# A change to a kernel

A Trainium2 kernel in raw Bass. Each change is traced through the code before it is run; then its result is given, and at the end why.

## The inputs

From the reference program:

~~~python
D_MODEL = 1024
BATCH = 1
SEQ = 256
DEPTH = 2
HEAD_DIM_ATTN = 64
N_HEADS_SB = 8
N_HEADS_DIL = 8
WIDTH_SB = N_HEADS_SB * HEAD_DIM_ATTN
WIDTH_DIL = N_HEADS_DIL * HEAD_DIM_ATTN
ATTN_WIDTH = WIDTH_SB + WIDTH_DIL
DIL_CONFIGS = ((128, 1), (512, 4), (2048, 16))
Q_BLOCK = 128
NUM_BUCKETS = 32
MAX_DISTANCE = 2048
N_HEADS_MLSTM = 8
HEAD_DIM_MLSTM = D_MODEL // N_HEADS_MLSTM
MLSTM_WIDTH = N_HEADS_MLSTM * HEAD_DIM_MLSTM
MLSTM_CHUNK = 128
CONV_WIDTH = 4
FORGET_BIAS_LO = 3.0
FORGET_BIAS_HI = 6.0
D_FF = 2816
N_EVEN = (DEPTH + 1) // 2
N_ODD = DEPTH // 2
EPS = 1e-6
N_EVEN_2 = (DEPTH + 1) // 2
N_ODD_2 = DEPTH // 2
HEAD_DIM = 64
NEG = -1e30
BIG = 1e30
NORM_EPS = 1e-6
N_BUCKETS = 32
MAX_DISTANCE_2 = 1024
N_BIAS_HEADS = 8
NSA_HEADS = 8
NSA_KV_HEADS = 2
NSA_GROUP = NSA_HEADS // NSA_KV_HEADS
CMP_LEN = 32
CMP_STRIDE = 16
CMP_HIDDEN = 256
SLC_BLOCK = 64
SLC_TOPN = 16
NSA_WINDOW = 512
NSA_QBLOCK = 128
MOBA_HEADS = 8
MOBA_BLOCK = 256
MOBA_TOPK = 3
MLA_HEADS = 4
def setup_inputs(seed=0):
    out = dict(first_inputs(seed))
    for name, value in second_inputs(seed + 1).items():
        if name != "x":
            out[name + "_2"] = value
    return out
def setup_inputs(seed=0):
    import zlib
    import numpy as np
    out = dict(_drawn_inputs(seed))
    spreads = {}
    factors = {'mlstm_head_g': 3.473,
     'rel_table_2': 3.129,
     'final_norm_2': 8.362,
     'norm_mix_2': 8.0,
     'norm_ffn_2': 3.498,
     'nsa_pos_k_2': 8.0,
     'nsa_pos_v_2': 8.0,
     'nsa_ck_w1_2': 4.53,
     'nsa_ck_w2_2': 5.074,
     'mla_q_norm_2': 8.0,
     'mla_kv_norm_2': 8.0,
     'mla_w_q_up_2': 3.111,
     'swa_sinks_2': 46.57}
    for name, (base, spread) in spreads.items():
        noise = np.random.default_rng([zlib.crc32(name.encode()), seed]).standard_normal(out[name].shape)
        drawn = base * np.exp(spread * noise) if base else spread * noise
        out[name] = jnp.asarray(drawn.astype(out[name].dtype))
    for name, factor in factors.items():
        out[name] = (out[name] * factor).astype(out[name].dtype)
    return out
~~~

## The kernel

This version passes the check below. Parts that the changes do not touch are left out, as marked.

~~~python
import math
from contextlib import ExitStack
import numpy as np
import concourse.bass as bass
from concourse import mybir
F32 = mybir.dt.float32
F32R = mybir.dt.float32r
ALU = mybir.AluOpType
ACT = mybir.ActivationFunctionType
AX = mybir.AxisListType
P = 128
T = 256
# ... lines 13 to 27 left out
PARTS = 3
LOOP = 6
GAINBUFS = 4
SLOT = 2048
# ... lines 32 to 87 left out
def build(nc, I, out):
    ctx = ExitStack()
    with ctx:
# ... lines 91 to 112 left out
        rw_high = sb("router_high", [P, P], F32R)
        rw_low = sb("router_low", [P, P], F32R)
        stat = sb("stat", [P, 8])
        psum = ctx.enter_context(nc.psum_tensor("psum", [P, 8, 512], F32))
        wh = [sb(f"wh{i}", [P, SLOT], F32R) for i in range(PARTS - 1)]
        wl = [sb(f"wl{i}", [P, SLOT], F32R) for i in range(PARTS - 1)]
        wh.append(nc.alloc_sbuf_tensor_at("wh2", [P, SLOT], F32R, offset=wide_addr))
# ... lines 120 to 124 left out
        piece_used = sem("piece_used")
        freed = sem("slot_freed")
        high = sem("high")
# ... lines 128 to 193 left out
        def moe_chunk(which, layer, c, i):
            e = c // EC if i is None else i + c // EC
# ... lines 196 to 206 left out
        def parts(n, shape):
            k, w = shape
            return [b[n % PARTS][:, 0:k * w].rearrange("p (k w) -> p k w", k=k) for b in (wh, wl)]
# ... lines 210 to 312 left out
        PADDED = [name for name in SOFT if SOFT[name]["pad"] is not None]
        at, steps = 0, 0
        for spec in SOFT.values():
            spec["head0"], spec["step0"], spec["steps"] = at, steps, 3 if spec["pad"] is None else 5
            at, steps = at + spec["heads"], steps + spec["heads"] * spec["steps"]
        STAGES = []
        stream = []
        def add(name, *args, gains=0, pieces=()):
            STAGES.append((name, args, gains))
# ... lines 322 to 326 left out
        for layer in range(2):
# ... lines 328 to 331 left out
            add("ffn", FC, False, pieces=[("ffn", (layer, 0), FC)])
# ... lines 333 to 347 left out
            add("ffn", FC, False, pieces=[("ffn", (layer, 1), FC)])
            add("residual", "norm", 0.5, gains=1)
        for layer in range(2):
# ... lines 351 to 370 left out
            add("ffn", E * EC, True, pieces=[("moe", (layer, 0), E * EC)])
# ... lines 372 to 374 left out
        for name, _, _ in STAGES:
# ... lines 376 to 385 left out
        assert len(GAINS) == sum(s[2] for s in STAGES)
# ... lines 387 to 390 left out
        JOINED = [s > 0 and (name, STAGES[s - 1][0]) in (("norm", "residual"), ("final", "residual"),
                                                         ("turn", "norm"), ("soft", "soft"), ("ffn", "router"),
                                                         ("ffn", "setup"),
                                                         ("residual", "ffn"), ("residual", "outproj"))
                  for s, (name, _, _) in enumerate(STAGES)] + [False]
        CROSSED = [3 * (s - sum(JOINED[1:s + 1])) for s in range(len(STAGES) + 1)]
# ... lines 397 to 402 left out
        def _(sp):
            def load(n, src, shape, i=None):
                if i is not None:
                    sp.wait_ge(freed, i * LOOP + (n - RING + 1))
                elif n >= RING:
# ... lines 408 to 427 left out
            for kind, what, more in stream:
# ... lines 429 to 431 left out
                elif kind == "ffn":
                    chunked(n, lambda which, c, i: ffn_chunk(which, *what, c if i is None else i * 2 + c), more)
# ... lines 434 to 438 left out
        def _(pool):
# ... lines 440 to 502 left out
            for s, (name, args, used) in enumerate(STAGES):
# ... lines 504 to 529 left out
                if name == "ffn" and INSTANCE[s] in ADA_TURNS:
# ... lines 531 to 537 left out
                for _ in range(used):
# ... lines 539 to 544 left out
        for name, args, _ in STAGES:
            PIECE0.append(n_piece)
            SQ0.append(n_sq)
            n_piece += (3 * args[0] if name == "ffn" else len(PROJ[args[0]]) if name == "project"
                        else SLOTS.get(name, 0))
            n_sq += 2 if name in ("norm", "final") or (name == "residual" and args[0] == "norm") else 0
        SPLIT0 = [PIECE0[s] - sum(SLOTS.get(n, 0) for n, _, _ in STAGES[:s] if n != "outproj")
                  for s in range(len(STAGES))]
        SPREAD0 = [sum(a[0] in ("ada", "gate") for n, a, _ in STAGES[:s] if n in ("norm", "residual"))
                   for s in range(len(STAGES))]
        def early(s):
            if s < len(STAGES) and STAGES[s][0] == "outproj":
                return [GU] * max(0, 2 - PIECE0[s] % PARTS)
            if s >= len(STAGES) or STAGES[s][0] not in ("ffn", "project"):
                return []
            if STAGES[s][0] == "ffn":
                return [GU] * (3 if STAGES[s][1][1] else 2)
            return [(KT, n) for n in WIDTHS[STAGES[s][1][0]][0:2]]
        def early_lows(s):
            return 1 if STAGES[s - 1][0] == "turn" else len(early(s))
        def ran(s, *names):
            return sum(n in names for n, _, _ in STAGES[:s])
        def wait_tile(eng, s, t):
            if t == 0:
                eng.wait_ge(tile_done, ran(s, "residual") + 1)
            else:
                eng.wait_ge(piece_used, PIECE0[s])
        def k_gate(s):
            return sum(n == "residual" and a[0] == "gate" for n, a, _ in STAGES[:s])
        GAIN0 = [sum(u for _, _, u in STAGES[:s]) for s in range(len(STAGES))]
        EXTRA = {"setup": 7 * 16, "mlstm": 10 * 16, "even": 16 * 16, "odd": 18 * 16}
        def ffn_bases(k):
            if k < 4:
                return k * FC, 3 * k * FC
            return 4 * FC + (k - 4) * E * EC, 12 * FC + 4 * (k - 4) * E * EC
        def wait_gain(eng, g):
            eng.wait_ge(gain_in[g % GAINBUFS], 16 * (g // GAINBUFS + 1))
        GB, UB = 4, 6
        route = big[:, 4096:8192]
        routing = big[:, 0:4096].rearrange("p (e t) -> p e t", e=E)
        cv = wide_flat[:, 0:4096].rearrange("p (m t) -> p m t", t=T)
        mE = [wide_flat[:, 4096 + W3 * i:4096 + W3 * (i + 1)] for i in range(2)]
        raw = big[:, 0:TT * H * VW].rearrange("p (t h w) -> p t h w", t=TT, h=H)
        hid = nrm[:, :, :].rearrange("p t (h w) -> p t h w", h=H)
        qm = big[:, O_QM:O_QM + 1536].rearrange("p (t h w) -> p t h w", t=TT, h=MH)
        blocksF = [big[:, N_F + 480 * i:N_F + 480 * (i + 1)].rearrange("p (j v n) -> p j v n", j=16, v=2)
                   for i in range(2)]
        cS = wide_flat[:, 0:256].rearrange("p (h t n) -> p h t n", h=H, t=TT)
        cPT = wide_flat[:, 1024:3072]
        cqT = wide_flat[:, 0:3 * T].rearrange("p (k t) -> p k t", t=T)
        @block.tensor
        def _(pe):
            def mm(out_, lhsT, rhs, start, stop, **kw):
                return pe.matmul(out_, lhsT, rhs, start=start, stop=stop, **kw)
            def piece_in(n, i=None):
                if i is None:
                    pe.wait_ge(loaded[n % RING], slot_count(n))
                else:
                    pe.wait_ge(loaded[n % RING], i * (16 * LOOP // RING) + slot_count(n))
            def used(last, n, i=None):
                last.then_inc(piece_used, 1)
                pe.wait_ge(piece_used, n + 1 if i is None else i * LOOP + (n + 1))
                pe.nop().then_inc(freed, 1)
            def split_in(n, i=None):
                pe.wait_ge(freed, n + 1 if i is None else i * LOOP + (n + 1))
            def three(out_, stationary, moving, first, last):
                (sh, sl), (mh, ml) = stationary, moving
                mm(out_, sh, mh, first, False)
                mm(out_, sh, ml, False, False)
                return mm(out_, sl, mh, False, last)
            def both(ap, *index):
                return [a[index] for a in ap]
            xs = (xh, xl)
            def setup(s, k):
                pe.wait_ge(extra_in, EXTRA["setup"])
                pe.transpose(psum[:, 0, 0:8], aux[0:8, 16:144], ident[0:8, 0:8])
                mm(psum[0:8, 1, 0:W3], aux[0:32, 0:8], big[0:32, 0:W3], True, True)
                mm(psum[0:8, 2, 0:W3], aux[0:32, 8:16], big[0:32, R_REL:R_REL + W3], True, True)
                mm(psum[0:8, 3, :], aux[0:32, 8:16], big[0:32, R_PAD:R_PAD + 512], True, True).then_inc(setup_pe, 1)
            def turn_pads():
                pe.wait_ge(setup_dve, 3)
                for i in range(2):
                    for t in range(TT):
                        lo, at = 383 - P * t, 32 * i + 8 * t
                        pe.transpose(psum[:, 4, at:at + 8], pad_m[i][:, lo + 1:lo + 1 + P], ident[0:8, 0:8])
                        last = pe.transpose(psum[:, 4, at + 16:at + 24], pad_b[i][:, lo:lo + P], ident[0:8, 0:8])
                last.then_inc(setup_pe, 1)
            def flip_pads():
# ... lines 633 to 638 stand in the diff
                    if JOINED[s] and half == 0:
                        pe.wait_ge(normed, 2 * ran(s, "norm") - 2 + t + 1)
                    for i in range(4):
# ... lines 642 to 647 stand in the diff
                steps = 4 if moe else 3
                def gate_up_products(c, i=None):
                    if c >= 2:
                        v = h0 + steps * (c - 1)
                        pe.wait_ge(hidden, v if i is None else i * (2 * steps) + v)
                    for which, bank in (("g", GB + c % 2), ("u", UB + c % 2)):
                        n = chunk_piece(n0, which, c, chunks)
                        split_in(n, i)
                        w = parts(n, GU)
                        for f in range(2):
                            for kt in range(KT):
                                last = three(psum[:, bank, f * T:(f + 1) * T],
                                             both(w, slice(0, P), kt, slice(f * P, (f + 1) * P)),
                                             both(xs, slice(0, P), kt, slice(0, T)), kt == 0, kt == KT - 1)
                        last.then_inc(piece_used, 1)
                def down_products(c, i=None):
                    v = h0 + steps * (c + 1)
                    pe.wait_ge(hidden, v if i is None else i * (2 * steps) + v)
                    n = chunk_piece(n0, "d", c, chunks)
                    split_in(n, i)
                    w, h = parts(n, DN), (hh[c % 2], hl[c % 2])
                    def product(f, t, half):
                        return three(psum[:, 2 * t + half, :],
                                     both(h, slice(0, P), f, slice(t * P, (t + 1) * P)),
                                     both(w, slice(0, P), f, slice(half * 512, (half + 1) * 512)),
                                     c == 0 and f == 0, c == chunks - 1 and f == 1)
                    if c < chunks - 1:
                        for f in range(2):
                            for t in range(TT):
                                for half in range(2):
                                    last = product(f, t, half)
                        last.then_inc(piece_used, 1)
                    else:
                        for t in range(TT):
                            for half in range(2):
                                for f in range(2):
                                    last = product(f, t, half)
                            last.then_inc(tile_done if t == 0 else piece_used, 1)
                gate_up_products(0)
                gate_up_products(1)
                if moe:
                    spread_routing(k - 4)
                down_products(0)
                with pe.Fori(0, loop_pairs(chunks)) as i:
                    for c in (1, 2):
                        gate_up_products(c + 1, i)
                        down_products(c, i)
                for c in range(1 + 2 * loop_pairs(chunks), chunks):
                    if c + 1 < chunks:
                        gate_up_products(c + 1)
                    down_products(c)
            def project(s, k, name):
                widths = WIDTHS[name]
                for j, pieces in enumerate(PROJ[name]):
                    n = PIECE0[s] + j
                    if j >= 4:
                        pe.wait_ge(proj_read, PROJ_AT[name] + j - 3)
                    split_in(n)
                    w = parts(n, (KT, widths[j]))
                    at = 0
                    for kind, c, m, _, _ in pieces:
                        for t in range(TT if kind in ("N", "V") else m // P):
                            for kt in range(KT):
                                if kind in ("N", "V"):
                                    width, a, b = m, both(xs, slice(0, P), kt, slice(t * P, (t + 1) * P)), \
                                        both(w, slice(0, P), kt, slice(c, c + m))
                                else:
                                    width, b, a = T, both(xs, slice(0, P), kt, slice(0, T)), \
                                        both(w, slice(0, P), kt, slice(c + t * P, c + (t + 1) * P))
                                last = three(psum[:, j % 4, at:at + width], a, b, kt == 0, kt == KT - 1)
                            at += width
                    last.then_inc(piece_used, 1)
            def outproj(s, k):
                for j in range(4):
                    n = PIECE0[s] + j
                    split_in(n)
                    w = parts(n, GU)
                    for t in range(TT):
                        for kt in range(KT):
                            last = three(psum[:, 2 * t + j // 2, (j % 2) * 256:(j % 2 + 1) * 256],
# ... lines 728 to 732 left out
            def stick(s, k):
                def scores(h):
# ... lines 735 to 738 left out
                    mm(psum[:, h % 2, 0:T], key[:, 0:P], q, True, True)
                    mm(psum[:, h % 2, T:W3], key[:, P:T], q[:, P:T], True, True).then_inc(stick_pe, 1)
                def later(h):
# ... lines 742 to 745 left out
                    mm(psum[:, b, 0:T], const[:, C_AFTER:C_AFTER + P], sp_h[:, 0:T], True, False,
                       skip_group_check=True)
                    mm(psum[:, b, P:T], const[:, C_ONES:C_ONES + P], sp_h[:, T:W3], False, True,
                       skip_group_check=True)
                    mm(psum[:, b, T:W3], const[:, C_AFTER:C_AFTER + P], sp_h[:, T:W3], True, True)\
                        .then_inc(stick_pe, 1)
                def values(h):
# ... lines 753 to 755 left out
                    mm(psum[:, 4, 64 * h:64 * h + 64], w[:, 0:P], v[:, 0], True, True)
                    mm(psum[:, 5, 64 * h:64 * h + 64], w[:, P:T], v[:, 0], True, False)
                    return mm(psum[:, 5, 64 * h:64 * h + 64], w[:, T:W3], v[:, 1], False, True)
# ... lines 759 to 765 left out
            def soft_attention(s, k, name):
                a = SOFT[name]
                h0, s0, n, dv = a["head0"], a["step0"], a["steps"], a["dv"]
                def scores(h):
                    if h >= 2:
                        pe.wait_ge(biased, s0 + n * (h - 2) + 1)
                    elif JOINED[s]:
                        pe.wait_ge(biased, s0)
                    parts = a["parts"](h)
                    for lo, hi, t in ((0, P, 0), (P, W3, 1)):
                        for i, (q, key) in enumerate(parts):
                            last = mm(psum[:, h % 2, lo:hi], q[:, t * P:(t + 1) * P], key[:, 0:hi - lo],
                                      i == 0, i == len(parts) - 1)
                    last.then_inc(score, 1)
                def turn_probs(h):
                    pe.wait_ge(expd, 2 * (h0 + h + 1))
                    if h >= 2 or JOINED[s]:
                        pe.wait_ge(p_read, h0 + h - 1)
                    for i in range(3):
                        last = pe.transpose(psum[:, 2 + h % 2, i * P:(i + 1) * P],
                                            wide[:, 0, h, i * P:(i + 1) * P], ident)
                    last.then_inc(p_turned, 1)
                def values(h):
                    pe.wait_ge(p_read, h0 + h + 1)
                    if JOINED[s] and h == 0:
                        pe.wait_ge(scaled, 2 * ran(s, "soft"))
                    p, c = PT[h % 2], slice(h * dv, (h + 1) * dv)
                    mm(psum[:, 4, c], p[:, 0:P], a["v"](h, 0), True, True)
                    mm(psum[:, 5, c], p[:, P:T], a["v"](h, 0), True, False)
                    mm(psum[:, 5, c], p[:, T:W3], a["v"](h, 1), False, True).then_inc(headout, 1)
                scores(0)
                scores(1)
                for h in range(a["heads"]):
                    turn_probs(h)
                    if h + 2 < a["heads"]:
                        scores(h + 2)
                    if h >= 1:
                        values(h - 1)
                values(a["heads"] - 1)
            def gates(s, k):
                pe.wait_ge(extra_in, EXTRA["mlstm"])
                pe.transpose(psum[:, 0, 0:64], aux[0:64, 16:144], ident[0:64, 0:64])
                for t in range(TT):
                    for i in range(2):
                        at = S_MG + 16 * t + 8 * i
                        last = pe.transpose(psum[0:8, 2 + i, t * P:(t + 1) * P], small[:, at:at + 8], ident)
                last.then_inc(gates_pe, 1)
                pe.wait_ge(gates_act, 2)
                for t in range(TT):
                    pe.transpose(psum[:, 1, 8 * t:8 * t + 8], aux[0:8, A_G + t * P:A_G + (t + 1) * P], ident[0:8, 0:8])
                    last = pe.transpose(psum[:, 1, 16 + 8 * t:24 + 8 * t],
                                        aux[0:8, A_F + t * P:A_F + (t + 1) * P], ident[0:8, 0:8])
                last.then_inc(gates_pe, 1)
            def mlstm(s, k):
                def products(h):
                    if h >= 2:
                        pe.wait_ge(ml_dve, 4 * (h - 1))
                    mm(psum[:, h % 2, 0:T], spread(ident[0:8, h], 1, P), aux[0:8, A_L:A_L + T], True, True)\
                        .then_inc(ml_pe, 1)
                    mm(psum[:, 2 + h % 2, 0:T], cv[:, 8 + h, 0:P], cv[:, h, :], True, True)
                    mm(psum[:, 2 + h % 2, T:W3], cv[:, 8 + h, P:T], cv[:, h, P:T], True, True).then_inc(ml_pe, 1)
                def values(h):
                    pe.wait_ge(ml_dve, 4 * (h + 1))
                    if h >= 2:
                        pe.wait_ge(ml_act, 2 * h - 1)
                    p, b = PT[h % 2], 4 + h % 2
                    mm(psum[:, b, 0:VW], p[:, 0:P], vM[:, 0, h, :], True, True)
                    mm(psum[:, b, VW:2 * VW], p[:, P:T], vM[:, 0, h, :], True, False)
                    mm(psum[:, b, VW:2 * VW], p[:, T:W3], vM[:, 1, h, :], False, True).then_inc(ml_pe, 1)
                products(0)
                for h in range(H):
                    if h + 1 < H:
                        products(h + 1)
                    values(h)
            def spread_vector(g, bank):
                wait_gain(pe, g)
                for half in range(2):
                    last = mm(psum[:, bank + half, :], const[:, C_ONES:C_ONES + P],
                              gain[g % GAINBUFS][:, half * 512:(half + 1) * 512], True, True)
                return last
            def norm(s, k, m):
                if m is not None:
                    if k_gate(s):
                        pe.wait_ge(gate_copied, k_gate(s))
                    spread_vector(GAIN0[s] + 1, 4)
                    spread_vector(GAIN0[s] + 2, 6).then_inc(spread_pe, 1)
                elif k == 1:
                    flip_pads()
            def residual(s, k, kind, coef):
                if k == 0:
# ... lines 856 to 861 stand in the diff
                pe.transpose(psum[:, 0, 32:64], aux[0:32, P:2 * P], ident[0:32, 0:32]).then_inc(comp_pe, 1)
                pe.wait_ge(comp_dve, 9)
                for i in range(2):
                    for half in range(2):
                        n = PIECE0[s] + 2 * i + half
                        piece_in(n)
                        w = slot(n, GU)
                        for kt in range(KT):
                            j = half * KT + kt
                            last = mm(psum[0:30, 1 + i, 0:256], blocksF[i][:, j, :, :], w[:, kt, :],
                                      j == 0, j == 15)
                        used(last, n)
                pe.wait_ge(comp_act, 1)
                for i in range(2):
                    for half in range(2):
                        at = N_U + 256 * i + P * half
                        last = pe.transpose(psum[:, 3, (2 * i + half) * 30:(2 * i + half + 1) * 30],
                                            big[0:30, at:at + P], ident[0:30, 0:30])
                last.then_inc(comp_pe, 1)
                pe.wait_ge(comp_dve, 10)
                for v in range(2):
                    for half in range(2):
                        g = N_GT + 30 * half + NCMP * v
                        mm(psum[64 * v:64 * v + 64, 4, 0:NCMP], aux[:, 256 + 64 * half:320 + 64 * half],
                           big[:, g:g + NCMP], half == 0, half == 1)
                for v in range(2):
                    for half in range(2):
                        g = N_GT + 60 + 30 * half + NCMP * v
                        last = mm(psum[0:NCMP, 5, 64 * v:64 * v + 64], big[:, g:g + NCMP],
                                  aux[:, 384 + 64 * half:448 + 64 * half], half == 0, half == 1)
                last.then_inc(comp_pe, 1)
            def cmp_attention(s, k):
                for h in range(H):
                    p0, c = 64 * (h // 4), N_Q + (h % 4) * T
                    for t in range(TT):
                        at = (2 * h + t) * 16
                        last = mm(psum[:, (0, 7)[h // 4], at:at + NCMP], big[p0:p0 + 64, c + t * P:c + (t + 1) * P],
                                  big[p0:p0 + 64, N_KCMP:N_KCMP + NCMP], True, True)
                last.then_inc(cmp_pe, 1)
                pe.wait_ge(cmp_act, 2)
                for i in range(2 * H):
                    last = pe.transpose(psum[0:NCMP, 1 + i // 4, (i % 4) * P:(i % 4 + 1) * P],
                                        cS[:, i // 2, i % 2, 0:NCMP], ident)
                last.then_inc(cmp_pe, 1)
                pe.wait_ge(cmp_act, 3)
                for h in range(H):
                    for t in range(TT):
                        i = 2 * h + t
                        v = N_VCMP + 64 * (h // 4)
                        last = mm(psum[:, 5 + t, 64 * h:64 * h + 64], cPT[0:NCMP, i * P:(i + 1) * P],
                                  big[0:NCMP, v:v + 64], True, True)
                last.then_inc(cmp_pe, 1)
            def latent(s, k):
                pe.wait_ge(lat_dve, 1)
                for t in range(TT):
                    for i in range(2):
                        pe.transpose(psum[:, 0, i * T + t * P:i * T + (t + 1) * P],
                                     big_n(O_CQ, 256)[:, t, i * P:(i + 1) * P], ident)
                    last = pe.transpose(psum[:, 1, t * P:(t + 1) * P], big_n(O_CKV, P)[:, t, :], ident)
                last.then_inc(lat_pe, 1)
                pe.wait_ge(lat_dve, 2)
                n = PIECE0[s]
                piece_in(n)
                w = slot(n, (2, 768))
                for t in range(TT):
                    for lo, hi in ((0, 512), (512, 768)):
                        for i in range(2):
                            last = mm(psum[:, 2 + 2 * t + lo // 512, 0:hi - lo], cqT[:, i, t * P:(t + 1) * P],
                                      w[:, i, lo:hi], i == 0, i == 1)
                used(last, n)
                piece_in(n + 1)
                w = slot(n + 1, (1, 1024))
                for t in range(TT):
                    for half in range(2):
                        last = mm(psum[:, (6, 0)[t] + half, :], cqT[:, 2, t * P:(t + 1) * P],
                                  w[:, 0, half * 512:(half + 1) * 512], True, True)
                used(last, n + 1)
                pe.wait_ge(lat_act, 3)
                pe.wait_ge(lat_dve, 3)
                for h in range(MH):
# ... lines 942 to 949 left out
            def router(s, k):
                for t in range(TT):
                    for kt in range(KT):
                        last = three(psum[:, 0, E * t:E * t + E], both(xs, slice(0, P), kt, slice(t * P, (t + 1) * P)),
                                     both((rw_high, rw_low), slice(0, P), slice(E * kt, E * kt + E)),
                                     kt == 0, kt == KT - 1)
                last.then_inc(route_pe, 1)
            def spread_routing(k):
# ... lines 958 to 961 left out
                for j in range(2):
# ... lines 963 to 965 left out
                    for e in range(E // 2):
                        last = mm(psum[:, e // 2, (e % 2) * T:(e % 2 + 1) * T],
                                  spread(ident[0:E, e + j * E // 2], 1, P), route[0:E, 1024:1024 + T], True, True)
                    last.then_inc(route_pe, 1)
            fns = {"setup": setup, "turn": turn, "ffn": ffn, "project": project, "outproj": outproj,
# ... lines 971 to 974 left out
            for s, (name, args, _) in enumerate(STAGES):
# ... lines 976 to 979 left out
        def _(act):
# ... lines 981 to 985 left out
            def high_part(n, shape, i=None):
                act.wait_ge(loaded[n % RING], slot_count(n) if i is None
                            else i * (16 * LOOP // RING) + slot_count(n))
                if n >= PARTS:
                    v = n - PARTS + 1
                    act.wait_ge(piece_used, v if i is None else i * LOOP + v)
                w = shape[0] * shape[1]
                act.activation(wh[n % PARTS][:, 0:w], ring[n % RING][:, 0:w], ACT.Copy).then_inc(high, 1)
# ... lines 994 to 1019 left out
            def ffn(s, k, chunks, moe):
# ... lines 1021 to 1025 left out
                def silu_of_gate(c, i=None):
                    v = chunk_piece(n0, "g", c, chunks) + 1
                    act.wait_ge(piece_used, v if i is None else i * LOOP + v)
                    if c >= 2:
                        v = h0 + n * (c - 1)
                        act.wait_ge(hidden, v if i is None else i * (2 * n) + v)
# ... lines 1032 to 1053 left out
            def project(s, k, name):
                widths = WIDTHS[name]
                act.wait_ge(ada_out, 16 * {"attn": 3, "mlstm": 9}.get(name, 12))
                for j, pieces in enumerate(PROJ[name]):
# ... lines 1058 to 1061 left out
                    for kind, c, m, dst, scale in pieces:
# ... lines 1063 to 1065 left out
                        elif kind == "V":
                            src = psum[:, b, 0:512].rearrange("p (t h w) -> p t h w", t=TT, h=2)
                        elif kind == "TT":
                            src = psum[:, b, 0:512]
                        elif kind == "T":
# ... lines 1071 to 1106 left out
            def soft_attention(s, k, name):
# ... lines 1108 to 1118 left out
                if a["pad"] is not None:
# ... lines 1120 to 1200 left out
            fns = {"setup": setup, "norm": norm, "turn": turn, "ffn": ffn, "project": project,
# ... lines 1202 to 1205 left out
            for s, (name, args, _) in enumerate(STAGES):
                if name in fns:
                    fns[name](s, INSTANCE[s], *args)
                if name in ("ffn", "outproj"):
# ... lines 1210 to 1214 left out
        def _(dve):
# ... lines 1216 to 1225 left out
            def setup(s, k):
# ... lines 1227 to 1231 left out
                link(dve.tensor_copy(rw_high[:, :], small[:, S_RW:S_RW + P]))
                tt(rw_low[:, :], small[:, S_RW:S_RW + P], rw_high[:, :].bitcast(F32), ALU.subtract)
# ... lines 1234 to 1264 left out
            def norm(s, k, m):
# ... lines 1266 to 1268 left out
                for t in range(TT):
# ... lines 1270 to 1274 left out
                    if m is None:
# ... lines 1276 to 1282 left out
                for _ in range(1 if m is None else 3):
# ... lines 1284 to 1295 left out
            def low_part(s, n, shape, i=None):
                v = SPLIT0[s] + n - PIECE0[s] + 1
                dve.wait_ge(high, v if i is None else i * LOOP + v)
                w = shape[0] * shape[1]
                tt(wl[n % PARTS][:, 0:w], ring[n % RING][:, 0:w], wh[n % PARTS][:, 0:w].bitcast(F32), ALU.subtract)\
# ... lines 1301 to 1308 left out
            def ffn(s, k, chunks, moe):
# ... lines 1310 to 1314 left out
                def hidden_features(c, i=None, e=None):
                    def at(v, per_pair):
                        return v if i is None else i * per_pair + v
# ... lines 1318 to 1333 left out
                def step(c, i=None, e=None):
# ... lines 1335 to 1338 left out
                    if moe and i is None and c == 0:
# ... lines 1340 to 1405 left out
            def biased_scores(name, h):
# ... lines 1407 to 1418 left out
                if a["pad"] is not None:
# ... lines 1420 to 1422 left out
            def soft_attention(s, k, name):
# ... lines 1424 to 1445 left out
                if a["pad"] is not None:
# ... lines 1447 to 1453 left out
                if a["gate"] is not None:
                    link(tt(inv, inv, gate_of(a["gate"]), ALU.mult))
                if JOINED[s + 1]:
                    biased_scores(STAGES[s + 1][1][0], 0)
                    biased_scores(STAGES[s + 1][1][0], 1)
                dve.wait_ge(headout, h0 + heads)
                for t in range(TT):
# ... lines 1461 to 1463 left out
                    if a["gate"] is None:
# ... lines 1465 to 1687 left out
            fns = {"setup": setup, "norm": norm, "turn": turn, "ffn": ffn, "project": project,
# ... lines 1689 to 1693 left out
            for s, (name, args, _) in enumerate(STAGES):
# ... lines 1695 to 1709 left out
    I = {name: nc.dram_tensor(f"in_{name}", a.shape, F32, kind="ExternalInput").ap() for name, a in arrays.items()}
# ... lines 1711 to 1714 left out
~~~

## The check

Each version is built for the chip and then run in the instruction-level simulator with its race detector on. The run must end, and the outputs must be finite and agree with the reference within bounds. A version can fail by a data race, a semaphore race, a deadlock, NaN or inf, wrong values, a read of memory that it has not written, or a refusal by the build. The simulator fills memory that was never written with NaN and refuses most reads of bytes that still belong to an earlier tile.

## Change 1, to the kernel above

~~~diff
--- before.py
+++ after.py
@@ -633,6 +633,9 @@
                 pe.wait_ge(setup_dve, 4)
                 mm(psum[:, 5, 0:64], const[:, C_FLIP:C_FLIP + P], small[:, S_PAD:S_PAD + 64], True, True)\
                     .then_inc(setup_pe, 1)
+            def keep_running(n):
+                for _ in range(n):
+                    mm(psum[:, 7, 0:256], wh[0][:, 0:P], wh[0][:, 0:256], True, True)
             def turn(s, k):
                 for q in range(4):
                     t, half = q // 2, q % 2
@@ -642,6 +645,8 @@
                         f = (4 * half + i) * P
                         last = pe.transpose(psum[:, q, i * P:(i + 1) * P], nrm[:, t, f:f + P], ident)
                     last.then_inc(turned, 1)
+                if STAGES[s + 1][0] == "ffn" and k > 0:
+                    keep_running(24)
             def ffn(s, k, chunks, moe):
                 n0 = PIECE0[s]
                 c0, h0 = ffn_bases(k)
@@ -856,6 +861,8 @@
                     turn_pads()
                 if kind == "gate":
                     spread_vector(GAIN0[s], 4).then_inc(spread_pe, 1)
+                elif STAGES[s + 1][1][0] is None:
+                    keep_running(36)
             def compress(s, k):
                 pe.wait_ge(extra_in, EXTRA["even"])
                 pe.transpose(psum[:, 0, 0:32], aux[0:32, 0:P], ident[0:32, 0:32])
~~~

### Trace

1. The hunks in order.
 - Hunk 1 adds `keep_running(n)`: n matmuls into `psum[:, 7, 0:256]`, stationary `wh[0][:, 0:P]`, moving `wh[0][:, 0:256]`, start and stop True, no semaphore.
 - Hunk 2 calls `keep_running(24)` at the end of `turn` when the next stage is "ffn" and `k > 0`.
 - Hunk 3 calls `keep_running(36)` in `residual` when kind is not "gate" and `STAGES[s + 1][1][0] is None`.

2. Legality. `wh` tiles are `[P, SLOT]` F32R with SLOT = 2048, so columns 0:256 exist. K = 128, M = 128, N = 256; 256 fp32 is 1024 bytes, half of bank 7. The operands share one dtype and `three` already uses F32R slices of `wh`. The operand form closes.

3. Who writes `wh[0]`? `act.activation(wh[n % PARTS][:, 0:w], ring[n % RING][:, 0:w], ACT.Copy).then_inc(high, 1)`, for every converted piece n with n % 3 == 0. Its only gate against the TensorE is `act.wait_ge(piece_used, v)` with `v = n - PARTS + 1`, which for n = 3 is 1: piece 0 used. The new reads raise no semaphore. Can ScalarE therefore write `wh[0]` while they run?

4. Which pieces are split early? `early(s)` returns `[GU] * 2` for a dense ffn, 3 for a moe ffn. At a turn before an ffn with PIECE0 = N, pieces N and N+1 are converted ahead of the ffn. Their gates are `piece_used >= N - 2` and `>= N - 1`, values reached when the previous stage's pieces finish, before the turn's transposes. If N or N+1 is 0 mod 3, the early conversion targets `wh[0]`.

5. Numbers for the first FFN: k for turn counts its instances, so `k > 0` drops the first turn, where `wh[0]` would be unwritten. A dense ffn has `3 * args[0]` pieces, FC chunks, so an ffn's length is 0 mod 3. With FC = 2816/256 = 11 that is 33 pieces. After the first ffn, PIECE0 is 33, 33 % 3 = 0. If the next piece stage begins at 33, piece 33 goes to `wh[0]`, and its gate is `piece_used >= 31`.

6. Is the residual's call ordered with that? For the residual after an ffn, the TensorE's last products raise `tile_done` for t = 0 and `piece_used` for t = 1. Piece 33's conversion needs only `piece_used >= 31`, which is piece 30 used, the slot's previous occupant. It precedes the end of ffn's last down, piece 32. So ScalarE may write `wh[0]` from then on, while the 36 matmuls read `wh[0]` after the last down product. No wait on `high` or `freed` stands in `keep_running`. Does a TensorE wait on `freed` come first? The `split_in` waits for piece 33 come later, in a later stage. The actual ScalarE call to split early is in lines left out; when it runs is not shown.

7. Does the turn's wait on normalisation close it? `pe.wait_ge(normed, ...)` orders VectorE's norm before the transposes. VectorE's low parts wait on `high`, so had VectorE already done piece N's low part before norm, ScalarE's write would be ordered transitively. `early_lows(s)` counts 1 when the previous stage is "turn", which suggests the low part is tied to the turn. Nothing printed places it before `normed`, and for the residual no such wait comes at all.

8. Bank 7 as destination. The last down products write `psum[:, 2 * t + half, :]`, banks 0 to 3; gate and up use GB = 4, 5 and UB = 6, 7. Chunk 10's up is in bank 6, chunk 9's in bank 7; VectorE read bank 7 before the `hidden` value that `down_products` waits on. `spread_vector(GAIN0[s] + 2, 6)` writes banks 6 and 7 in an ada norm; for m None there is no spread. The residual guard `STAGES[s + 1][1][0] is None` selects that plain norm, so no spread follows. Before a turn after an ada norm, bank 7 holds the second vector, read by VectorE before its normalised output; `normed` orders this. Bank 7 closes on the printed lines.

9. A non-norm successor: `STAGES[s + 1][1][0]` indexes args. For "final" with empty args this would raise an index error. The `add` for it is among omitted lines, so this is not settled.

10. Weighing. The destination is ordered and never read. The source is not: `wh[0]` is reused by ScalarE under `piece_used`, which the new reads never delay. With 33 pieces in the first dense ffn the next piece lands in slot 0. The forecast is a data race on `wh[0]` between the ScalarE conversion and the unsignalled matmul reads.

Verdict before the run: it fails with a data race (chance of passing: 20 in 100).

### Result

The version failed with a data race.

~~~text
RaceCondition: Single-core race (core 0)
WRITE(wh0) without proper synchronization with prior op READ(wh0) which is PE instruction #1384, but this WRITE is only synchronized with PE instructions through #1340.
Prior Instruction I-2003 :  PE Matmult out=[dt.float32@psum_set+3584:[[4096, 128], [1, 256]]] in=[dt.float32r@wh0_set:[[2048, 128], [1, 256]], dt.float32r@wh0_set:[[2048, 128], [1, 128]]] start_tensor_calc=True stop_tensor_calc=True tile_size=(128, 128) tile_position=(0, 0) 
Current Instruction I-9890 : ACT Activation wait:S[piece_used]>=31 out=[dt.float32r@wh0_set:[[2048, 128], [1, 2048]]] in=[dt.float32@ring0_set:[[2048, 128], [1, 2048]], 0, 1, 0] func=ActivationFunctionType.Copy  update:S[high]++1
~~~

## Trying a fix

Step 6 found it. `turn_pads` issues 8 transposes and the residual 36 matmuls: 1340 + 8 + 36 = 1384, so the read is likely the last residual filler. The write, piece 33's (31 + 2), never waits for it. The `turn` call also reads `wh[0]` and raises nothing; both need operands never rewritten.

~~~diff
--- before.py
+++ after.py
@@ -636,5 +636,5 @@
             def keep_running(n):
                 for _ in range(n):
-                    mm(psum[:, 7, 0:256], wh[0][:, 0:P], wh[0][:, 0:256], True, True)
+                    mm(psum[:, 7, 0:P], ident[0:P, 0:P], ident[0:P, 0:P], True, True)
             def turn(s, k):
                 for q in range(4):
~~~

Both calls now read only `ident`, which every full transpose in `turn` has already read before the first filler, so no reused weight slot is involved and both counts stay. The output narrows to 128 columns of bank 7. Left-out lines could still write `ident` or read bank 7 late; the printed uses make both unlikely. The F32 operands are a different matmul form, but the printed kernel multiplies by slices of `ident` elsewhere. Chance of passing: 88 in 100.

The patched version passed the check.

The run confirms that with `ident` as operand neither filler call trips the check; it was not run on a chip. The patch cures the fault and adds no wait, giving up the F32R `wh` operands and half the 256 moving columns; that `ident` is F32 rests on a left-out line. Only the two calls together were tested, and the message names a read of the residual's call alone, so whether the `turn` call races by itself is not shown. "both need operands never rewritten" is too strong: a count awaited by ScalarE before its write would also serve. That `ident` stays unwritten rests on left-out lines.

## Why change 1 failed

The next writer of a slot must be ordered after every read of it. Before the change the printed TensorE readers of `wh[0]` were the products of pieces, and each piece's last product raised `piece_used` (for `outproj` that line is left out). The residual's fillers come after the products that bring `piece_used` to 31 and raise nothing themselves, so ScalarE's wait at 31 is met without them.

The filler products are never consumed, and ScalarE's write does not depend on the read. The Trainium skill's page "SBUF — State Buffer" gives TensorE and ScalarE separate ports. A chip would therefore likely get the same outputs (not run).

The trace in hindsight. The forecast was right, and step 6 decided it.

Step 6's "from then on" is too early for this write. By the printed loops, with 11 chunks, the first ffn's last product is TensorE instruction 4 + 16 + 11 × 120 = 1340, counting `setup`, `turn` and `ffn`. ScalarE was ordered through it by something that the printed lines do not show, so step 3's "only gate against the TensorE" holds for the lines of `high_part` alone. The added reads come later still, so the forecast stands.

FC = 11 in step 5 rested on a left-out definition; the counts fit it. Its remark that `wh[0]` "would be unwritten" at the first turn was a guess. Step 6 left the early conversion's place unseen, and the result shows that piece 33's conversion is not ordered after the filler reads. Step 8's claim that VectorE had read bank 7 rested on left-out lines; the patched version still writes the first 128 columns of that bank and passes. Step 9's doubt about an index error is settled, since the build went through.

To carry over. When filler instructions are added that read a rotating buffer, check that the next writer into that slot is ordered after those reads, by a count that they or a later matmul raise or by any other wait, even if their results are thrown away.
